# A change to a kernel

A Trainium2 kernel in Tile for eight cores. Each change is traced through the code before it is run; then its result is given, and at the end why.

## The reference

~~~python
import jax, jax.numpy as jnp
from jax import lax
import numpy as np
D_MODEL = 1024
BATCH = 1
SEQ = 1024
DEPTH = 1
HEAD_DIM = 64
N_Q_HEADS = 8
N_KV_HEADS = 2
ATTN_WIDTH = N_Q_HEADS * HEAD_DIM
KV_WIDTH = N_KV_HEADS * HEAD_DIM
CONV_WIDTH = D_MODEL - ATTN_WIDTH
MIX_WIDTH = ATTN_WIDTH + CONV_WIDTH
CONV_KERNEL = 31
WINDOW = 128
BLOCK = 128
ROPE_THETA = 10000.0
EPS = 1e-6
IN_WIDTH = ATTN_WIDTH + 2 * KV_WIDTH + ATTN_WIDTH + 2 * CONV_WIDTH + CONV_WIDTH
kernel_name = "hybrid_swa_sink_conformer_adaln"
def _rms_norm(t, w):
    tf = t.astype(jnp.float32)
    y = tf * lax.rsqrt(jnp.mean(tf * tf, axis=-1, keepdims=True) + EPS)
    return (y * w.astype(jnp.float32)).astype(t.dtype)
def _layer_norm(t, w, b):
    tf = t.astype(jnp.float32)
    mu = jnp.mean(tf, axis=-1, keepdims=True)
    var = jnp.mean(jnp.square(tf - mu), axis=-1, keepdims=True)
    y = (tf - mu) * lax.rsqrt(var + EPS)
    return (y * w.astype(jnp.float32) + b.astype(jnp.float32)).astype(t.dtype)
def _rope_tables(seq_len):
    inv = ROPE_THETA ** (-jnp.arange(0, HEAD_DIM, 2, dtype=jnp.float32) / HEAD_DIM)
    ang = jnp.arange(seq_len, dtype=jnp.float32)[:, None] * inv[None, :]
    return jnp.cos(ang), jnp.sin(ang)
def _apply_rope(t, cos, sin):
    tf = t.astype(jnp.float32)
    t1, t2 = jnp.split(tf, 2, axis=-1)
    c_, s_ = cos[None, :, None, :], sin[None, :, None, :]
    return jnp.concatenate([t1 * c_ - t2 * s_, t2 * c_ + t1 * s_], axis=-1).astype(t.dtype)
def _sliding_window_sink_attention(q, k, v, sinks):
    B, S, _, dh = q.shape
    nb = S // BLOCK
    G = N_Q_HEADS // N_KV_HEADS
    qb = q.reshape(B, nb, BLOCK, N_KV_HEADS, G, dh)
    def band(t):
        tb = t.reshape(B, nb, BLOCK, N_KV_HEADS, dh)
        prev = jnp.concatenate([jnp.zeros_like(tb[:, :1]), tb[:, :-1]], axis=1)
        return jnp.concatenate([prev, tb], axis=2)
    kb, vb = band(k), band(v)
    s = jnp.einsum('bnqhgd,bnkhd->bnhgqk', qb, kb,
                   preferred_element_type=jnp.float32) * (dh ** -0.5)
    qi = jnp.arange(BLOCK)[:, None]
    kj = jnp.arange(2 * BLOCK)[None, :]
    dist = qi + BLOCK - kj
    local = (dist >= 0) & (dist < WINDOW)
    exists = (jnp.arange(nb)[:, None, None] > 0) | (kj[None] >= BLOCK)
    mask = local[None] & exists
    s = jnp.where(mask[None, :, None, None], s, -jnp.inf)
    sink = sinks.astype(jnp.float32).reshape(1, 1, N_KV_HEADS, G, 1, 1)
    m = jnp.maximum(jnp.max(s, axis=-1, keepdims=True), sink)
    p = jnp.exp(s - m)
    p = p / (jnp.sum(p, axis=-1, keepdims=True) + jnp.exp(sink - m))
    o = jnp.einsum('bnhgqk,bnkhd->bnqhgd', p.astype(v.dtype), vb)
    return o.reshape(B, S, N_Q_HEADS * dh)
def _conformer_conv(u, conv_w, conv_b, ln_w, ln_b):
    a, g = jnp.split(u, 2, axis=-1)
    z = a * jax.nn.sigmoid(g)
    z = lax.conv_general_dilated(
        z, conv_w[:, None, :], window_strides=(1,),
        padding=[(CONV_KERNEL - 1, 0)],
        dimension_numbers=('NWC', 'WIO', 'NWC'),
        feature_group_count=CONV_WIDTH) + conv_b
    z = _layer_norm(z, ln_w, ln_b)
    return jax.nn.silu(z)
def setup_float32(seed: int = 0) -> dict:
    key = jax.random.key(0)
    ks = jax.random.split(key, 16)
    f32 = jnp.float32
    n = lambda k, shape, s: jax.random.normal(k, shape, f32) * s
    return {
        "x": n(ks[0], (BATCH, SEQ, D_MODEL), 1.0),
        "c": n(ks[1], (BATCH, D_MODEL), 1.0),
        "w_ada": n(ks[2], (DEPTH, D_MODEL, 3 * D_MODEL), 0.5 * D_MODEL ** -0.5),
        "b_ada": n(ks[3], (DEPTH, 3 * D_MODEL), 0.02),
        "norm_w": 1.0 + n(ks[4], (DEPTH, D_MODEL), 0.02),
        "w_in": n(ks[5], (DEPTH, D_MODEL, IN_WIDTH), D_MODEL ** -0.5),
        "q_norm_w": 1.0 + n(ks[6], (DEPTH, HEAD_DIM), 0.02),
        "k_norm_w": 1.0 + n(ks[7], (DEPTH, HEAD_DIM), 0.02),
        "sinks": n(ks[8], (DEPTH, N_Q_HEADS), 0.5),
        "conv_w": n(ks[9], (DEPTH, CONV_KERNEL, CONV_WIDTH), CONV_KERNEL ** -0.5),
        "conv_b": n(ks[10], (DEPTH, CONV_WIDTH), 0.02),
        "ln_w": 1.0 + n(ks[11], (DEPTH, CONV_WIDTH), 0.02),
        "ln_b": n(ks[12], (DEPTH, CONV_WIDTH), 0.02),
        "w_out": n(ks[13], (DEPTH, MIX_WIDTH, D_MODEL), MIX_WIDTH ** -0.5),
    }
def reference_float32(x, c, w_ada, b_ada, norm_w, w_in, q_norm_w, k_norm_w, sinks,
              conv_w, conv_b, ln_w, ln_b, w_out):
    B, S, _ = x.shape
    cos, sin = _rope_tables(S)
    c_act = jax.nn.silu(c)
    splits = (ATTN_WIDTH,
              ATTN_WIDTH + KV_WIDTH,
              ATTN_WIDTH + 2 * KV_WIDTH,
              2 * ATTN_WIDTH + 2 * KV_WIDTH,
              2 * ATTN_WIDTH + 2 * KV_WIDTH + 2 * CONV_WIDTH)
    for l in range(DEPTH):
        shift, scale, gate = jnp.split(c_act @ w_ada[l] + b_ada[l], 3, axis=-1)
        h = _rms_norm(x, norm_w[l]) * (1.0 + scale[:, None, :]) + shift[:, None, :]
        proj = h @ w_in[l]
        q, k, v, gate_a, u, gate_b = jnp.split(proj, splits, axis=-1)
        q = q.reshape(B, S, N_Q_HEADS, HEAD_DIM)
        k = k.reshape(B, S, N_KV_HEADS, HEAD_DIM)
        v = v.reshape(B, S, N_KV_HEADS, HEAD_DIM)
        q = _apply_rope(_rms_norm(q, q_norm_w[l]), cos, sin)
        k = _apply_rope(_rms_norm(k, k_norm_w[l]), cos, sin)
        y_a = _sliding_window_sink_attention(q, k, v, sinks[l]) * jax.nn.silu(gate_a)
        y_b = _conformer_conv(u, conv_w[l], conv_b[l], ln_w[l], ln_b[l]) * jax.nn.silu(gate_b)
        y = jnp.concatenate([y_a, y_b], axis=-1) @ w_out[l]
        x = x + gate[:, None, :] * y
    return x
_drawn_inputs = setup_float32
def setup_float32(seed=0):
    import zlib
    import numpy as np
    out = dict(_drawn_inputs(seed))
    spreads = {}
    factors = {'b_ada': 7.04,
     'norm_w': 8.0,
     'q_norm_w': 8.0,
     'k_norm_w': 8.0,
     'sinks': 64.0,
     'conv_b': 26.486,
     'ln_w': 39.335,
     'ln_b': 40.595}
    for name, (base, spread) in spreads.items():
        noise = np.random.default_rng([zlib.crc32(name.encode()), seed]).standard_normal(out[name].shape)
        drawn = base * np.exp(spread * noise) if base else spread * noise
        out[name] = __import__('jax').numpy.asarray(drawn.astype(out[name].dtype))
    for name, factor in factors.items():
        out[name] = (out[name] * factor).astype(out[name].dtype)
    return out
def setup_inputs():
    return {k: jnp.asarray(v).astype(jnp.bfloat16) for k, v in setup_float32(0).items()}
def reference(**inputs):
    out = reference_float32(**{k: v.astype(jnp.float32) for k, v in inputs.items()})
    return jax.tree.map(lambda v: v.astype(jnp.bfloat16), out)
~~~

## The kernel

This version passes the check below.

~~~python
import contextlib
import numpy as np
import ml_dtypes
from concourse import bass, mybir
from concourse.libnrt import PhysicalAddress, get_dma_mask_from_physical, logical_to_physical_core_id
F32 = mybir.dt.float32
F32R = mybir.dt.float32r
BF16 = mybir.dt.bfloat16
I32 = mybir.dt.int32
ACT = mybir.ActivationFunctionType
ALU = mybir.AluOpType
AX = mybir.AxisListType
S, D, DH = 1024, 1024, 64
KT = D // 128
CK = 31
EPS = 1e-6
NEG = -1.0e30
GROUPS = [list(range(8))]
BF = ml_dtypes.bfloat16
def input_shard_spec():
    return {
        "w_ada": (None, ("core_a", "core_b", "hbm"), None),
        "c": (None, ("core_a", "core_b", "hbm")),
    }
def _tables():
    inv = 10000.0 ** (-np.arange(0, DH, 2, dtype=np.float32) / DH)
    ang = np.arange(S, dtype=np.float32)[:, None] * inv[None, :]
    cs = np.zeros((S + 128, 128), np.float32)
    cs[128:, 0:32] = cs[128:, 32:64] = np.cos(ang)
    cs[128:, 64:96] = -np.sin(ang)
    cs[128:, 96:128] = np.sin(ang)
    qi = np.arange(128)[:, None]
    kj = np.arange(256)[None, :]
    dist = qi + 128 - kj
    ok = (dist >= 0) & (dist < 128)
    m = np.where(ok, 0.0, NEG).astype(np.float32)
    m0 = np.where(ok & (kj >= 128), 0.0, NEG).astype(np.float32)
    tab = np.zeros((8, 128, 384), np.float32)
    flg = np.zeros((8, 128, 4), np.float32)
    masks = np.zeros((8, 128, 2, 256), np.float32)
    for c in range(8):
        rg, g = c // 2, c % 2
        for b in range(3):
            tab[c, :, b * 128 : b * 128 + 128] = cs[rg * 256 + b * 128 : rg * 256 + b * 128 + 128]
        flg[c, :, 0] = 0.0 if rg == 0 else 1.0
        flg[c, :, 1] = 1.0 - g
        flg[c, :, 2] = g
        masks[c, :, 0] = m0 if rg == 0 else m
        masks[c, :, 1] = m
    return tab.reshape(8 * 128, 384), flg.reshape(8 * 128, 4), masks.reshape(8 * 128, 512).astype(BF)
class _InOrder:
    def __init__(self, tc, eng):
        self.tc, self.eng, self.prev = tc, eng, None
    def add(self, i):
        if self.prev is not None:
            self.tc.add_manual_dep(
                i.ins, self.prev.ins.name,
                mybir.DependencyInfo(mybir.DependencyClass.NoSync, mybir.DependencyReason.DATA), reason="issue order",
            )
        self.prev = i
        return i
    def __getattr__(self, name):
        call = getattr(self.eng, name)
        return lambda *a, **k: self.add(call(*a, **k))
def _route(arm, rank):
    me = arm.logical % 8
    base = arm.logical - me
    node = arm.node_id_4
    src = logical_to_physical_core_id(arm.logical, node)
    dst = logical_to_physical_core_id(base + rank, node)
    pa = PhysicalAddress.from_phys(dst, node_id=node)
    mask = get_dma_mask_from_physical(src, dst)
    return dict(pid=pa.pnc, routing_id=pa.rid, dma_engine_mask=mask), bin(mask).count("1")
def kernel(tc, ins, outs):
    nc = tc.nc
    V, SC, G, PE, SY = engines = [_InOrder(tc, e) for e in (nc.vector, nc.scalar, nc.gpsimd, nc.tensor, nc.sync)]
    tab_np, flg_np, mask_np = _tables()
    tab_d = nc.inline_tensor(tab_np, name="percore")
    flg_d = nc.inline_tensor(flg_np, name="flagtab")
    mask_d = nc.inline_tensor(mask_np, name="masktab")
    id_d = nc.inline_tensor(np.eye(128).astype(BF), name="identtab")
    pid = nc.partition_id()
    g = pid % 2
    oth = (pid + 1) % 2
    rg2 = (pid // 2) * 2
    hb = (rg2 + 7) % 8
    x = ins["x"][0]
    w_in = ins["w_in"][0]
    w_out = ins["w_out"][0]
    w_ada = ins["w_ada"][0]
    out = outs[0][0]
    def after(dma, other):
        tc.add_manual_dep(
            dma.ins, other.ins.name,
            mybir.DependencyInfo(mybir.DependencyClass.Sync, mybir.DependencyReason.DATA), reason="hold bulk load",
        )
    with contextlib.ExitStack() as st:
        sb = st.enter_context(tc.sbuf_pool(name="sb", bufs=1))
        ps = st.enter_context(tc.psum_pool(name="ps", bufs=1))
        def T(shape, dt, name):
            return sb.tile(shape, dt, name=name)
        def B(bank, shape, name, dt=F32):
            return ps.tile(shape, dt, tag=f"b{bank}", name=name)
        cvec = T([128, 1], BF16, "cvec")
        ident = T([128, 128], BF16, "ident")
        wada = T([128, 2 * D], BF16, "wada")
        wadg = T([128, D], BF16, "wadg")
        xx = T([128, 3, D], BF16, "xx")
        vec = T([4 * KT, 128], BF16, "vec")
        lvec = T([6, 128], BF16, "lvec")
        cwn = T([CK, 256], BF16, "cwn")
        tab = T([128, 384], F32, "tab")
        flg = T([128, 4], F32, "flg")
        mask = T([128, 2, 256], BF16, "mask")
        wqk = T([128, 5, DH], BF16, "wqk")
        snk = T([128, 4], BF16, "snk")
        wqkv = T([128, KT, 384], BF16, "wqkv")
        wu = [T([128, KT, 256], BF16, f"wu{i}") for i in range(2)]
        wga = T([128, KT, 256], BF16, "wga")
        wgb = T([128, KT, 256], BF16, "wgb")
        wo = T([128, 2, 4, 512], BF16, "wo")
        xh = T([128, 2, 512], BF16, "xh")
        win_v = w_in.rearrange("(k p) c -> p k c", p=128)
        tiny = T([128, 1], F32, "tiny")
        mhalf = T([128, 5], F32, "mhalf")
        V.memset(mhalf[:], -0.5)
        SY.dma_start(out=wada[:, 0:D], in_=w_ada[:, 0:D])
        SC.dma_start(out=cvec[:], in_=ins["c"][0].rearrange("(p k) -> p k", k=1))
        SC.dma_start(out=wada[:, D : 2 * D], in_=w_ada[:, D : 2 * D])
        SC.dma_start(out=ident[:], in_=id_d[:, :])
        SC.activation(out=tiny[:], in_=mhalf[:, 0:1], func=ACT.Tanh)
        SC.dma_start(out=vec[0 : 3 * KT, :], in_=ins["b_ada"][0].rearrange("(k p) -> k p", p=128))
        SC.dma_start(out=vec[3 * KT : 4 * KT, :], in_=ins["norm_w"][0].rearrange("(k p) -> k p", p=128))
        for b in (1, 2, 0):
            blk = (hb, rg2, rg2 + 1)[b]
            SY.dma_start(out=xx[:, b, :], in_=x[bass.ds(blk * 128, 128), :])
        for i in range(2):
            SY.dma_start(out=wqkv[:, 4 * i : 4 * i + 4, 0:256], in_=win_v[:, 4 * i : 4 * i + 4, bass.ds(g * 256, 256)])
        G.dma_start(out=cwn[:], in_=ins["conv_w"][0][:, bass.ds(g * 256, 256)])
        G.dma_start(out=flg[:], in_=flg_d[bass.ds(pid * 128, 128), :])
        for j, nm in ((0, "conv_b"), (2, "ln_w"), (4, "ln_b")):
            G.dma_start(
                out=lvec[j : j + 2, :].rearrange("r (c q) -> r c q", c=2),
                in_=ins[nm][0][bass.ds(g * 256, 256)].rearrange("(c r q) -> r c q", c=2, r=2),
            )
        onesf = T([128, 128], F32, "onesf")
        ones = T([128, 1], BF16, "ones")
        warm = T([128, 512], BF16, "warm")
        V.memset(warm[:], 0.0)
        V.memset(onesf[:], 1.0)
        V.memset(ones[:], 1.0)
        pw = B(0, [128, 512], "pw")
        def dummy(n):
            for _ in range(n):
                PE.matmul(out=pw[:], lhsT=warm[:, 0:128], rhs=warm[:], start=True, stop=True)
        dummy(8)
        every = [T([128, 8, 512], BF16, f"every{b}") for b in range(2)]
        amine = T([128, 16], F32, "amine")
        aall = T([128, 8, 16], F32, "aall")
        gmine = T([128, 8], F32, "gmine")
        gall = T([128, 8, 8], F32, "gall")
        stm = [T([128, 2], F32, f"stm{b}") for b in range(2)]
        sto = [T([128, 2], F32, f"sto{b}") for b in range(2)]
        mixA = [T([128, 2, 128], BF16, f"mixA{b}") for b in range(2)]
        othA = [T([128, 2, 128], BF16, f"othA{b}") for b in range(2)]
        mixC = [T([128, 2, 128], BF16, f"mixC{b}") for b in range(2)]
        othC = [T([128, 2, 128], BF16, f"othC{b}") for b in range(2)]
        cc = st.enter_context(
            tc.collective(
                replica_groups=GROUPS, sems=18,
                shared_outs=[t[:] for t in (aall, gall, *sto, *othA, *othC, *every)],
            )
        )
        sem_a, sem_s, sem_m, sem_c, sem_e = cc.sems[0], cc.sems[1:3], cc.sems[3:5], cc.sems[5:7], [[cc.sems[7 + 4 * b + 2 * c : 9 + 4 * b + 2 * c] for c in range(2)] for b in range(2)]
        sem_l = cc.sems[15:17]
        sem_g = cc.sems[17]
        def pair_send(dst, src, sem):
            for arm in tc.SwitchCoreId([mybir.EngineType.Pool], n=128):
                r, cnt = _route(arm, (arm.logical % 8) ^ 1)
                cc.remote_dma(dst, src, remote_sem=sem, **r)
                cc.wait_inc(sem, cnt, acquire=[dst])
        cth = T([128, 1], F32, "cth")
        cact = T([128, 1], BF16, "cact")
        SC.activation(out=cth[:], in_=cvec[:], func=ACT.Tanh, scale=0.5)
        V.scalar_tensor_tensor(out=cact[:], in0=cth[:], scalar=1.0, in1=cvec[:], op0=ALU.add, op1=ALU.mult)
        ss = T([128, 3, 2], F32, "ss")
        rx = T([128, 3], F32, "rx")
        xn = T([128, 3, D], BF16, "xn")
        xT = T([128, KT, 256], BF16, "xT")
        hT = T([128, KT, 384], BF16, "hT")
        sq = T([128, 3, D], BF16, "sqx")
        vT = T([128, 4 * KT], F32, "vT")
        ada = T([128, 16], F32, "ada")
        lT = T([128, 6], F32, "lT")
        cw = T([128, 2, 32], BF16, "cw")
        id64 = T([128, 64], BF16, "id64")
        psm = B(1, [128, 104], "psm", BF16)
        pada = B(2, [128, 16], "pada")
        def sumsq(b):
            e = D if b == 0 else 512
            SC.activation(out=sq[:, b, 0:e], in_=xx[:, b, 0:e], func=ACT.Square, accum_out=ss[:, b, 0:1])
            if b:
                V.tensor_tensor_reduce(
                    out=sq[:, b, e:D], in0=xx[:, b, e:D], in1=xx[:, b, e:D], scale=1.0, scalar=D * EPS,
                    op0=ALU.mult, op1=ALU.add, accum_out=ss[:, b, 1:2],
                )
                V.tensor_tensor(out=ss[:, b, 0:1], in0=ss[:, b, 0:1], in1=ss[:, b, 1:2], op=ALU.add)
        def power(b):
            if b == 0:
                G.tensor_scalar(out=ss[:, b, 0:1], in0=ss[:, b, 0:1], scalar1=D * EPS, scalar2=None, op0=ALU.add)
            G.tensor_tensor(out=rx[:, b : b + 1], in0=ss[:, b, 0:1], in1=mhalf[:, 0:1], op=ALU.pow)
        def norm(b):
            V.tensor_scalar(out=xn[:, b, :], in0=xx[:, b, :], scalar1=rx[:, b : b + 1], scalar2=32.0, op0=ALU.mult, op1=ALU.mult)
        def transp(b):
            pt = B((5, 3, 4)[b], [128, KT, 128], "ptx", BF16)
            for k in range(KT):
                PE.transpose(out=pt[:, k, :], in_=xn[:, b, k * 128 : k * 128 + 128], identity=ident[:])
            return pt
        V.tensor_tensor(out=id64[:], in0=ident[:, 0:64], in1=ident[:, 64:128], op=ALU.add)
        for j in range(8):
            PE.matmul(out=pada[:, j : j + 1], lhsT=wada[:, j * 128 : j * 128 + 128], rhs=cact[:], start=True, stop=True)
        PE.transpose(out=psm[:, 64:96], in_=vec[:], identity=ident[0 : 4 * KT, 0 : 4 * KT])
        for j in range(8, 16):
            mv_last = PE.matmul(out=pada[:, j : j + 1], lhsT=wada[:, j * 128 : j * 128 + 128], rhs=cact[:], start=True, stop=True)
        for ct in range(2):
            PE.transpose(out=psm[:, 32 * ct : 32 * ct + CK], in_=cwn[:, ct * 128 : ct * 128 + 128], identity=ident[0:CK, 0:CK])
        sumsq(1)
        power(1)
        V.tensor_scalar(out=vT[:, 0:24], in0=psm[:, 64:88], scalar1=0.125, scalar2=None, op0=ALU.mult)
        V.tensor_copy(out=vT[:, 24:32], in_=psm[:, 88:96])
        nwT = vT[:, 24:32]
        V.scalar_tensor_tensor(out=amine[:], in0=pada[:], scalar=0.5, in1=vT[:, 0:16], op0=ALU.mult, op1=ALU.add)
        cc.remote_dma_broadcast_einops(aall[:], amine[:], remote_sem=sem_a, repeat="R p f -> S p R f")
        G.add(cc.last_trigger)
        cc.wait_inc(sem_a, 16, acquire=[aall[:]])
        dummy(4)
        sumsq(2)
        norm(1)
        px1 = transp(1)
        power(2)
        sumsq(0)
        power(0)
        V.tensor_scalar(
            out=cw[:, :, 0:CK], in0=psm[:, 0:64].rearrange("p (c k) -> p c k", c=2)[:, :, 0:CK], scalar1=0.5, scalar2=None, op0=ALU.mult
        )
        norm(2)
        px2 = transp(2)
        SC.copy(out=xT[:, :, 0:128], in_=px1[:])
        s1 = T([128, KT], F32, "s1")
        s1h = T([128, KT], F32, "s1h")
        shh = T([128, KT], F32, "shh")
        V.tensor_reduce(out=ada[:], in_=aall[:].rearrange("p r j -> p j r"), axis=AX.X, op=ALU.add)
        norm(0)
        V.scalar_tensor_tensor(out=s1[:], in0=ada[:, 8:16], scalar=1.0, in1=nwT, op0=ALU.add, op1=ALU.mult)
        V.tensor_copy(out=xT[:, :, 128:256], in_=px2[:])
        px0 = transp(0)
        PE.transpose(out=psm[:, 96:102], in_=lvec[:], identity=ident[0:6, 0:6])
        G.tensor_scalar(out=shh[:], in0=ada[:, 0:8], scalar1=flg[:, 0:1], scalar2=None, op0=ALU.mult)
        G.tensor_scalar(out=s1h[:], in0=s1[:], scalar1=flg[:, 0:1], scalar2=None, op0=ALU.mult)
        dummy(1)
        for i in range(2):
            d0 = SY.dma_start(out=wqkv[:, :, 256 + i * 64 : 320 + i * 64], in_=win_v[:, :, bass.ds(g * 64 + 512 + i * 128, 64)])
            after(d0, mv_last)
        SY.dma_start(out=wqk[:, 0:4, :], in_=ins["q_norm_w"][0:1, :].broadcast_to([4, DH]).partition_broadcast(128))
        SY.dma_start(out=wqk[:, 4, :], in_=ins["k_norm_w"][0].partition_broadcast(128))
        SY.dma_start(out=wu[1][:], in_=win_v[:, :, bass.ds(g * 256 + 1792, 256)])
        SY.dma_start(out=tab[:], in_=tab_d[bass.ds(pid * 128, 128), :])
        SY.dma_start(out=wu[0][:], in_=win_v[:, :, bass.ds(g * 256 + 1280, 256)])
        SY.dma_start(out=wadg[:], in_=w_ada[:, 2 * D : 3 * D])
        SY.dma_start(out=mask[:].rearrange("p a b -> p (a b)"), in_=mask_d[bass.ds(pid * 128, 128), :])
        SY.dma_start(out=snk[:], in_=ins["sinks"][0][bass.ds(g * 4, 4)].partition_broadcast(128))
        SY.dma_start(out=wga[:], in_=win_v[:, :, bass.ds(g * 256 + 768, 256)])
        for o, idx in ((0, g), (1, oth)):
            SY.dma_start(
                out=wo[:, o, 0:2, :], in_=w_out[bass.ds(idx * 256, 256), bass.ds(g * 512, 512)].rearrange("(i p) f -> p i f", p=128),
            )
        SY.dma_start(out=wgb[:], in_=win_v[:, :, bass.ds(g * 256 + 2304, 256)])
        for o, idx in ((0, g), (1, oth)):
            for ct in range(2):
                SY.dma_start(
                    out=wo[64 * ct : 64 * ct + 64, o, 2:4, :],
                    in_=w_out[bass.ds(idx * 256 + 512 + ct * 128, 128), bass.ds(g * 512, 512)].rearrange("(r q) f -> q r f", r=2),
                )
        SY.dma_start(out=xh[:], in_=x[bass.ds(rg2 * 128, 256), bass.ds(g * 512, 512)].rearrange("(b p) f -> p b f", p=128))
        pq = {1: B(6, [128, 256], "pq1"), 2: B(7, [128, 256], "pq2")}
        pkv = B(0, [128, 3, 128], "pkv")
        for k in range(KT):
            V.tensor_scalar(out=hT[:, k, 128:384], in0=xT[:, k, :], scalar1=s1[:, k : k + 1], scalar2=ada[:, k : k + 1], op0=ALU.mult, op1=ALU.add)
            SC.activation(out=hT[:, k, 0:128], in_=px0[:, k, :], func=ACT.Identity, scale=s1h[:, k : k + 1], bias=shh[:, k : k + 1])
            for b in (1, 2):
                PE.matmul(out=pq[b][:], lhsT=hT[:, k, b * 128 : b * 128 + 128], rhs=wqkv[:, k, 0:256], start=k == 0, stop=k == KT - 1)
        for b in (1, 2, 0):
            for k in range(KT):
                PE.matmul(out=pkv[:, b, :], lhsT=hT[:, k, b * 128 : b * 128 + 128], rhs=wqkv[:, k, 256:384], start=k == 0, stop=k == KT - 1)
        V.tensor_copy(out=lT[:], in_=psm[:, 96:102])
        gsum = T([128, 8], F32, "gsum")
        gs = T([128, 4], F32, "gs")
        gdg = T([128, 4, 128], F32, "gdg")
        gbc = T([128, 512], F32, "gbc")
        def gate_send():
            pgv = B(3, [128, 8], "pgv")
            for j in range(8):
                PE.matmul(out=pgv[:, j : j + 1], lhsT=wadg[:, j * 128 : j * 128 + 128], rhs=cact[:], start=True, stop=True)
            V.scalar_tensor_tensor(out=gmine[:], in0=pgv[:], scalar=0.5, in1=vT[:, 16:24], op0=ALU.mult, op1=ALU.add)
            cc.remote_dma_broadcast_einops(gall[:], gmine[:], remote_sem=sem_g, repeat="R p f -> S p R f")
            G.add(cc.last_trigger)
            cc.wait_inc(sem_g, 16, acquire=[gall[:]])
        dg = T([128, 2, CK, 64], BF16, "dg")
        def diag(ct, a, e):
            n = e - a
            G.tensor_tensor(
                out=dg[:, ct, a:e, :], in0=id64[:].unsqueeze(1).broadcast_to([128, n, 64]),
                in1=cw[:, ct, a:e].unsqueeze(2).broadcast_to([128, n, 64]), op=ALU.mult,
            )
        vv = T([128, 3, DH], BF16, "vv")
        kT = T([128, 3, 128], BF16, "kT")
        qT = T([128, 2, 2, 128], BF16, "qT")
        R = {}
        def rope(name, src, n, w, tabs):
            d = R[name] = {k: T([128, n, DH], F32, f"{k}{name}") for k in ("sq", "tw", "ra", "rb")}
            d.update({k: T([128, n], F32, f"{k}{name}") for k in ("rs", "ry")})
            d["rot"] = T([128, n, DH] if n == 4 else [128, n, 2, DH], BF16, f"rot{name}")
            d.update(src=src, n=n, w=w, tabs=tabs)
        for b in (1, 2):
            rope(
                b, pq[b][:].rearrange("p (h d) -> p h d", h=4), 4, wqk[:, 0:4, :],
                lambda a, w, b=b: tab[:, b * 128 + a : b * 128 + a + w].unsqueeze(1).broadcast_to([128, 4, w]),
            )
        rope(
            "k", pkv[:, :, 0:DH], 3, wqk[:, 4:5, :].broadcast_to([128, 3, DH]),
            lambda a, w: tab[:].rearrange("p (b f) -> p b f", b=3)[:, :, a : a + w],
        )
        def rope_sq(b):
            SC.activation(out=R[b]["sq"][:], in_=R[b]["src"], func=ACT.Square)
            if b == "k":
                SC.copy(out=vv[:], in_=pkv[:, :, DH:128])
        def rope_eps(b):
            V.tensor_scalar(out=R[b]["rs"][:], in0=R[b]["rs"][:], scalar1=DH * EPS, scalar2=None, op0=ALU.add)
        def rope_pow(b):
            d = R[b]
            G.tensor_tensor(out=d["ry"][:], in0=d["rs"][:], in1=mhalf[:, 0 : d["n"]], op=ALU.pow)
        def rope_read(b):
            d = R[b]
            tw, tb = d["tw"], d["tabs"]
            V.tensor_tensor(out=tw[:], in0=d["src"], in1=d["w"], op=ALU.mult)
            V.tensor_reduce(out=d["rs"][:], in_=d["sq"][:], axis=AX.X, op=ALU.add)
        def rope_mul(b):
            d = R[b]
            tw, ra, rb, tb = d["tw"], d["ra"], d["rb"], d["tabs"]
            V.tensor_tensor(out=ra[:], in0=tw[:], in1=tb(0, 64), op=ALU.mult)
            rope_eps(b)
            if b == 2:
                glu(1)
            V.tensor_tensor(out=rb[:, :, 0:32], in0=tw[:, :, 32:64], in1=tb(64, 32), op=ALU.mult)
            V.tensor_tensor(out=rb[:, :, 32:64], in0=tw[:, :, 0:32], in1=tb(96, 32), op=ALU.mult)
        def rope_add(b):
            d = R[b]
            V.tensor_tensor(out=d["ra"][:], in0=d["ra"][:], in1=d["rb"][:], op=ALU.add)
        def rope_end(b):
            d = R[b]
            if b == "k":
                V.tensor_tensor(
                    out=d["rot"][:], in0=d["ra"][:].unsqueeze(2).broadcast_to([128, 3, 2, DH]),
                    in1=d["ry"][:].unsqueeze(2).unsqueeze(3).broadcast_to([128, 3, 2, DH]), op=ALU.mult,
                )
            else:
                V.tensor_tensor(out=d["rot"][:], in0=d["ra"][:], in1=d["ry"][:].unsqueeze(2).broadcast_to([128, 4, DH]), op=ALU.mult)
        def rope_transp(b):
            rot = R[b]["rot"]
            n = 3 if b == "k" else 2
            pt = B(7 if b == "k" else 6, [128, n, 128], "ptq", BF16)
            for i in range(n):
                src = rot[:, i].rearrange("p a d -> p (a d)") if b == "k" else rot[:, 2 * i : 2 * i + 2, :].rearrange("p a d -> p (a d)")
                PE.transpose(out=pt[:, i, :], in_=src, identity=ident[:])
            (V.tensor_copy if b == 2 else SC.copy)(out=kT[:] if b == "k" else qT[:, b - 1], in_=pt[:])
        z = T([128, 2, 288], BF16, "z")
        pu = {}
        th = [T([128, 286], F32, f"th{i}") for i in range(2)]
        def proj_u(half, ct, bank):
            p = pu[half, ct] = B(bank, [128, 288], f"pu{half}{ct}")
            for k in range(KT):
                PE.matmul(
                    out=p[:, 0:286], lhsT=wu[half][:, k, ct * 128 : ct * 128 + 128], rhs=hT[:, k, 98:384], start=k == 0, stop=k == KT - 1
                )
            if half == 1:
                SC.activation(out=th[ct][:], in_=p[:, 0:286], func=ACT.Tanh, scale=0.5)
        def glu(ct):
            V.scalar_tensor_tensor(out=z[:, ct, 0:286], in0=th[ct][:], scalar=1.0, in1=pu[0, ct][:, 0:286], op0=ALU.add, op1=ALU.mult)
        sm = T([128, 2, 4, 258], F32, "sm")
        negsink = T([128, 4], F32, "negsink")
        A = {}
        def scores(b):
            d = A[b] = {k: T([128, 4], F32, f"{k}{b}") for k in ("negm", "den", "rden")}
            d["pb"] = T([128, 4, 258], BF16, f"pb{b}")
            d["pT"] = T([128, 4, 2, 128], BF16, f"pT{b}")
            d["psc"] = [B(e, [128, 2, 256], f"psc{e}") for e in range(2)]
            for i in range(2):
                for e in range(2):
                    PE.matmul(
                        out=d["psc"][e][:, i, :], lhsT=qT[e * 64 : e * 64 + 64, b, i, :],
                        rhs=kT[e * 64 : e * 64 + 64, b : b + 2, :].rearrange("p a f -> p (a f)"), start=True, stop=True,
                    )
        def smax(b, hs):
            d = A[b]
            negm, den, pb = d["negm"], d["den"], d["pb"]
            for h in hs:
                V.tensor_tensor_reduce(
                    out=sm[:, b, h, 0:256], in0=d["psc"][h % 2][:, h // 2, :], in1=mask[:, b, :], scale=-8.0, scalar=negsink[:, h : h + 1],
                    op0=ALU.add, op1=ALU.min, accum_out=negm[:, h : h + 1],
                )
                SC.activation(out=pb[:, h, 0:257], in_=sm[:, b, h, 0:257], func=ACT.Exp, scale=-1.0, bias=negm[:, h : h + 1], accum_out=den[:, h : h + 1])
        def soft(b, hs):
            d = A[b]
            h0 = hs[0]
            V.reciprocal(out=d["rden"][:, h0 : h0 + len(hs)], in_=d["den"][:, h0 : h0 + len(hs)])
            for h in hs:
                V.tensor_scalar(out=d["pb"][:, h, 0:256], in0=d["pb"][:, h, 0:256], scalar1=d["rden"][:, h : h + 1], scalar2=None, op0=ALU.mult)
        def ptrans_out(b):
            (V.tensor_copy if b else SC.copy)(out=A[b]["pT"][:], in_=A[b]["ppt"][:])
        def ptrans(b):
            d = A[b]
            ppt = d["ppt"] = B(7, [128, 4, 2, 128], f"ppt{b}", BF16)
            for h in range(4):
                for q in range(2):
                    PE.transpose(out=ppt[:, h, q, :], in_=d["pb"][:, h, q * 128 : q * 128 + 128], identity=ident[:])
        def po_tile(b):
            A[b]["po"] = B((6, 0)[b], [128, 256], f"po{b}")
        def av(b, hs):
            d = A[b]
            po = d["po"][:, 0:256].rearrange("p (i f) -> p i f", i=2)
            for h in hs:
                i, e = h // 2, h % 2
                for q in range(2):
                    PE.matmul(out=po[e * 64 : e * 64 + 64, i, :], lhsT=vv[:, b + q, :], rhs=d["pT"][:, h, q, :], start=q == 0, stop=q == 1)
        zc = [T([128, 2, 128], BF16, f"zc{b}") for b in range(2)]
        zq = [T([128, 2, 128], BF16, f"zq{b}") for b in range(2)]
        pz = []
        def conv(b, k0=0, k1=CK):
            if not pz:
                pz.extend(B(2 + r, [128, 512], f"pz{r}") for r in range(2))
            for k in range(k0, k1):
                for ct in range(2):
                    for r in range(2):
                        PE.matmul(
                            out=pz[r][64 * ct : 64 * ct + 64, b * 128 : b * 128 + 128], lhsT=dg[64 * r : 64 * r + 64, ct, k, :],
                            rhs=z[64 * r : 64 * r + 64, ct, k + 128 * b : k + 128 * b + 128], start=k == 0, stop=k == CK - 1,
                            tile_position=(64 * r, 64 * ct), skip_group_check=True,
                        )
        def conv_out(b, A=False, D=False):
            c0 = b * 128
            if A:
                SC.activation(out=zc[b][:, 0, :], in_=pz[0][:, c0 : c0 + 128], func=ACT.Identity, bias=lT[:, 0:1])
                SC.activation(out=zq[b][:, 0, :], in_=zc[b][:, 0, :], func=ACT.Square)
                return
            if D:
                V.tensor_scalar(out=zc[b][:, 1, :], in0=pz[1][:, c0 : c0 + 128], scalar1=lT[:, 1:2], scalar2=None, op0=ALU.add)
                if b:
                    ln_bcast(0, False)
                V.tensor_tensor(out=zq[b][:, 1, :], in0=zc[b][:, 1, :], in1=zc[b][:, 1, :], op=ALU.mult)
                return
        def stats_out(b):
            pst = pstt[b]
            V.tensor_scalar(out=stm[b][:, 0:1], in0=pst[:, 0:1], scalar1=1.0 / 512, scalar2=None, op0=ALU.mult)
            V.tensor_scalar(out=stm[b][:, 1:2], in0=pst[:, 1:2], scalar1=1.0 / 512, scalar2=EPS / 2, op0=ALU.mult, op1=ALU.add)
        pstt = {}
        def stats(b, out=True):
            pst = pstt[b] = B((7, 1)[b], [128, 2], f"pst{b}")
            for q, src in ((0, zc[b]), (1, zq[b])):
                for r in range(2):
                    PE.matmul(out=pst[:, q : q + 1], lhsT=src[:, r, :], rhs=ones[:], start=r == 0, stop=r == 1)
            if out:
                stats_out(b)
        mv = [T([128, 2], F32, f"mv{b}") for b in range(2)]
        var = [T([128, 1], F32, f"var{b}") for b in range(2)]
        rl = [T([128, 1], F32, f"rl{b}") for b in range(2)]
        ldg = [T([128, 2, 128], F32, f"ldg{b}") for b in range(2)]
        zn = [T([128, 2, 128], F32, f"zn{b}") for b in range(2)]
        zl = [T([128, 2, 128], BF16, f"zl{b}") for b in range(2)]
        def ln_var(b):
            V.tensor_tensor(out=mv[b][:], in0=stm[b][:], in1=sto[b][:], op=ALU.add)
            V.scalar_tensor_tensor(out=var[b][:], in0=mv[b][:, 0:1], scalar=-1.0, in1=mv[b][:, 0:1], op0=ALU.mult, op1=ALU.mult)
            V.tensor_scalar(out=var[b][:], in0=var[b][:], scalar1=mv[b][:, 1:2], scalar2=EPS, op0=ALU.add, op1=ALU.max)
        def ln_pow(b):
            G.tensor_tensor(out=rl[b][:], in0=var[b][:], in1=mhalf[:, 0:1], op=ALU.pow)
        def ln_bcast_mm(b):
            PE.matmul(
                out=pz[1 - b][:, 256:512], lhsT=onesf[:].bitcast(F32R), rhs=ldg[b][:].rearrange("p a f -> p (a f)").bitcast(F32R), start=True, stop=True, skip_group_check=True,
            )
        def ln_bcast(b, mm=True):
            V.tensor_scalar(out=ldg[b][:, 0, :], in0=ident[:], scalar1=rl[b][:], scalar2=None, op0=ALU.mult)
            V.tensor_scalar(out=ldg[b][:, 1, :], in0=ident[:], scalar1=rl[b][:], scalar2=mv[b][:, 0:1], op0=ALU.mult, op1=ALU.mult)
            if mm:
                ln_bcast_mm(b)
        def ln_apply(b):
            plb = pz[1 - b][:, 256:512].rearrange("p (a f) -> p a f", a=2)
            V.tensor_tensor(out=zn[b][:], in0=zc[b][:], in1=plb[:, 0:1, :].broadcast_to([128, 2, 128]), op=ALU.mult)
            V.tensor_tensor(out=zn[b][:], in0=zn[b][:], in1=plb[:, 1:2, :].broadcast_to([128, 2, 128]), op=ALU.subtract)
            for r in range(2):
                SC.activation(out=zl[b][:, r], in_=zn[b][:, r], func=ACT.Silu, scale=lT[:, 2 + r : 3 + r], bias=lT[:, 4 + r : 5 + r])
        def mix_conv(b):
            V.tensor_tensor(out=mixC[b][:], in0=zl[b][:], in1=sgb[:, :, b, :], op=ALU.mult)
        sga = T([128, 2, 2, 128], F32, "sga")
        sgb = T([128, 2, 2, 128], BF16, "sgb")
        pgt = {}
        def gate_a(half, k0=0, k1=KT):
            if "a" not in pgt:
                pgt["a"] = B(5, [128, 2, 256], "pga")
            p = pgt["a"]
            for i in (half,):
                for k in range(k0, k1):
                    PE.matmul(out=p[:, i, :], lhsT=wga[:, k, i * 128 : i * 128 + 128], rhs=hT[:, k, 128:384], start=k == 0, stop=k == KT - 1)
        def gate_b(half, k0=0, k1=KT):
            if "b" not in pgt:
                pgt["b"] = B(4, [128, 2, 256], "pgb")
            p = pgt["b"]
            for i in (half,):
                for k in range(k0, k1):
                    for ct in range(2):
                        c0 = ct * 128 + i * 64
                        PE.matmul(
                            out=p[64 * ct : 64 * ct + 64, i, :], lhsT=wgb[:, k, c0 : c0 + 64], rhs=hT[:, k, 128:384],
                            start=k == 0, stop=k == KT - 1, tile_position=(0, 64 * ct), skip_group_check=True,
                        )
        def silu(n):
            SC.activation(out=(sga if n == "a" else sgb)[:].rearrange("p i b f -> p i (b f)"), in_=pgt[n][:], func=ACT.Silu)
        def mix_attn(b):
            V.tensor_tensor(
                out=mixA[b][:], in0=A[b]["po"][:, 0:256].rearrange("p (i f) -> p i f", i=2), in1=sga[:, :, b, :], op=ALU.mult
            )
        wog = T([128, 2, 4, 512], BF16, "wog")
        def gate_out():
            V.tensor_reduce(out=gsum[:], in_=gall[:].rearrange("p r j -> p j r"), axis=AX.X, op=ALU.add)
            V.tensor_scalar(out=gs[:], in0=gsum[:, 0:4], scalar1=flg[:, 1:2], scalar2=None, op0=ALU.mult)
            V.scalar_tensor_tensor(out=gs[:], in0=gsum[:, 4:8], scalar=flg[:, 2:3], in1=gs[:], op0=ALU.mult, op1=ALU.add)
            V.tensor_tensor(
                out=gdg[:], in0=ident[:].unsqueeze(1).broadcast_to([128, 4, 128]), in1=gs[:].unsqueeze(2).broadcast_to([128, 4, 128]), op=ALU.mult
            )
            pg = B(4, [128, 512], "pg")
            PE.matmul(out=pg[:], lhsT=onesf[:].bitcast(F32R), rhs=gdg[:].rearrange("p k c -> p (k c)").bitcast(F32R), start=True, stop=True)
            SC.copy(out=gbc[:], in_=pg[:])
        def fold(*which):
            for o, i in which:
                G.tensor_tensor(out=wog[:, o, i, :], in0=wo[:, o, i, :], in1=gbc[:], op=ALU.mult)
        out_v = out.rearrange("(rg b p) (g f) -> b p rg g f", b=2, p=128, g=2)
        py = {}
        first, last = (mixA, mixA), (othC, othC)
        def contract(b, l, o, i0):
            if b not in py:
                py[b] = B(4 + b, [128, 512], f"py{b}")
            for i in range(2):
                PE.matmul(
                    out=py[b][:], lhsT=l[b][:, i, :], rhs=wog[:, o, i0 + i, :], start=i == 0 and l is first[b], stop=i == 1 and l is last[b],
                )
        def residual(b):
            V.tensor_tensor(out=every[b][:, 0, :], in0=py[b][:], in1=xh[:, b, :], op=ALU.add)
        def finish(b):
            for arm in tc.SwitchCoreId([mybir.EngineType.Pool, mybir.EngineType.SP], n=128):
                rank = arm.logical % 8
                sent = []
                ev = every[b][:].rearrange("p (rg g) f -> p rg g f", g=2)
                if not rank:
                    nc.sync.dma_start(out=out_v[b][:, 0, 0], in_=ev[:, 0, 0])
                for c in range(2):
                    rows = slice(c * 64, c * 64 + 64)
                    if rank:
                        r, cnt = _route(arm, 0)
                        cc.remote_dma(every[b][rows, rank, :], every[b][rows, 0, :], remote_sem=sem_e[b][c][min(rank // 2, 1)], local_sem=sem_l[b], **r)
                        sent.append(cnt)
                        continue
                    for part, ranks in enumerate((range(1, 2), range(2, 8))):
                        total = 0
                        for k in ranks:
                            src = logical_to_physical_core_id(arm.logical + k, arm.node_id_4)
                            dst = logical_to_physical_core_id(arm.logical, arm.node_id_4)
                            total += bin(get_dma_mask_from_physical(src, dst)).count("1")
                        cc.wait_inc(sem_e[b][c][part], total, acquire=[every[b][rows, ranks[0] : ranks[-1] + 1, :]])
                        if part:
                            nc.sync.dma_start(out=out_v[b][rows, 1:4], in_=ev[rows, 1:4])
                        else:
                            nc.sync.dma_start(out=out_v[b][rows, 0, 1], in_=ev[rows, 0, 1])
                if rank and b:
                    for l in sem_l:
                        cc.wait_inc(l, sum(sent), acquire_for_writing=[every[sem_l.index(l)][:, 0, :]], block_collective=True)
        diag(0, 0, 16)
        diag(1, 0, 16)
        diag(0, 16, CK)
        rope_sq(1)
        rope_sq("k")
        rope_sq(2)
        proj_u(1, 0, 1)
        proj_u(1, 1, 2)
        rope_read(1)
        rope_mul(1)
        rope_pow(1)
        rope_read("k")
        rope_add(1)
        diag(1, 16, CK)
        rope_mul("k")
        rope_pow("k")
        rope_end(1)
        rope_add("k")
        proj_u(0, 0, 4)
        rope_transp(1)
        rope_read(2)
        glu(0)
        rope_end("k")
        SC.activation(out=negsink[:], in_=snk[:], func=ACT.Copy, scale=-1.0)
        for b in range(2):
            SC.activation(out=sm[:, b, :, 256], in_=snk[:], func=ACT.Copy, scale=-1.0)
        proj_u(0, 1, 5)
        gate_send()
        rope_transp("k")
        rope_mul(2)
        rope_pow(2)
        rope_add(2)
        conv(0, 0, 8)
        scores(0)
        conv(0, 8, 24)
        rope_end(2)
        smax(0, (0, 1, 2))
        rope_transp(2)
        conv(0, 24, CK)
        gate_out()
        conv_out(0, A=True)
        smax(0, (3,))
        conv_out(0, D=True)
        gate_a(0, 0, 4)
        scores(1)
        gate_a(0, 4, 8)
        smax(1, (0, 1))
        stats(0)
        fold((0, 0), (0, 1), (1, 0), (1, 1))
        pair_send(sto[0][:], stm[0][:], sem_s[0])
        smax(1, (2, 3))
        SC.activation(out=tiny[:], in_=mhalf[:, 0:1], func=ACT.Silu)
        gate_a(1)
        conv(1)
        soft(0, (0, 1, 2, 3))
        ln_var(0)
        fold((0, 2), (0, 3))
        ln_pow(0)
        conv_out(1, A=True)
        conv_out(1, D=True)
        silu("a")
        ptrans(0)
        ptrans_out(0)
        gate_b(0, 0, 4)
        ln_bcast_mm(0)
        stats(1, False)
        gate_b(0, 4, 8)
        stats_out(1)
        fold((1, 2))
        pair_send(sto[1][:], stm[1][:], sem_s[1])
        gate_b(1)
        po_tile(0)
        av(0, (0, 1, 2, 3))
        ln_apply(0)
        silu("b")
        soft(1, (0, 1, 2, 3))
        ln_var(1)
        fold((1, 3))
        ln_pow(1)
        ptrans(1)
        mix_attn(0)
        mix_conv(0)
        pair_send(othA[0][:], mixA[0][:], sem_m[0])
        pair_send(othC[0][:], mixC[0][:], sem_c[0])
        contract(0, mixA, 0, 0)
        contract(0, mixC, 0, 2)
        ln_bcast(1)
        ptrans_out(1)
        ln_apply(1)
        po_tile(1)
        av(1, (0, 1, 2, 3))
        contract(0, othA, 1, 0)
        contract(0, othC, 1, 2)
        mix_attn(1)
        pair_send(othA[1][:], mixA[1][:], sem_m[1])
        residual(0)
        finish(0)
        mix_conv(1)
        pair_send(othC[1][:], mixC[1][:], sem_c[1])
        contract(1, mixA, 0, 0)
        contract(1, mixC, 0, 2)
        contract(1, othA, 1, 0)
        contract(1, othC, 1, 2)
        residual(1)
        finish(1)
~~~

## The check

Each version is built for the chip and then run in the instruction-level simulator with its race detector on. The run must end, and the outputs must be finite and agree with the reference within bounds. A version can fail by a data race, a semaphore race, a deadlock, NaN or inf, wrong values, a read of memory that it has not written, or a refusal by the build. The simulator fills memory that was never written with NaN and refuses most reads of bytes that still belong to an earlier tile. Tile gives a tile its slot at its first write; tiles of one tag take their slots in the order in which the code first writes them, while other ready work may be reordered; a deadlock over slots is found when the kernel is built. The race detector takes semaphore waits and drains, with what follows from them, as order. Queue order serves between TensorE's matmuls and transposes, except in the row-tile case below; on another engine it does not order a compute instruction's write after an earlier compute instruction's read, whatever the distance. It also counts as data races, when nothing orders them, two engines on one PSUM bank and 32-partition quadrant, reads included; two matmuls from different row tiles of one tiling mode into one bank and quadrant; and two Pool instructions in which different Q7 cores both read or both write the same 16 partitions, the cores being counted from each operand's start partition. A wait on an engine's compute instruction covers its earlier compute instructions. Most reads of SBUF or PSUM bytes last written under another tensor's name are refused, padding included.

## Change 1, to the kernel above

~~~diff
--- before.py
+++ after.py
@@ -124,25 +124,19 @@
         tiny = T([128, 1], F32, "tiny")
         mhalf = T([128, 5], F32, "mhalf")
         V.memset(mhalf[:], -0.5)
+        G.dma_start(out=ident[:], in_=id_d[:, :])
         SY.dma_start(out=wada[:, 0:D], in_=w_ada[:, 0:D])
         SC.dma_start(out=cvec[:], in_=ins["c"][0].rearrange("(p k) -> p k", k=1))
         SC.dma_start(out=wada[:, D : 2 * D], in_=w_ada[:, D : 2 * D])
-        SC.dma_start(out=ident[:], in_=id_d[:, :])
         SC.activation(out=tiny[:], in_=mhalf[:, 0:1], func=ACT.Tanh)
         SC.dma_start(out=vec[0 : 3 * KT, :], in_=ins["b_ada"][0].rearrange("(k p) -> k p", p=128))
         SC.dma_start(out=vec[3 * KT : 4 * KT, :], in_=ins["norm_w"][0].rearrange("(k p) -> k p", p=128))
         for b in (1, 2, 0):
             blk = (hb, rg2, rg2 + 1)[b]
             SY.dma_start(out=xx[:, b, :], in_=x[bass.ds(blk * 128, 128), :])
-        for i in range(2):
-            SY.dma_start(out=wqkv[:, 4 * i : 4 * i + 4, 0:256], in_=win_v[:, 4 * i : 4 * i + 4, bass.ds(g * 256, 256)])
+        SY.dma_start(out=wqkv[:, 0:4, 0:256], in_=win_v[:, 0:4, bass.ds(g * 256, 256)])
         G.dma_start(out=cwn[:], in_=ins["conv_w"][0][:, bass.ds(g * 256, 256)])
         G.dma_start(out=flg[:], in_=flg_d[bass.ds(pid * 128, 128), :])
-        for j, nm in ((0, "conv_b"), (2, "ln_w"), (4, "ln_b")):
-            G.dma_start(
-                out=lvec[j : j + 2, :].rearrange("r (c q) -> r c q", c=2),
-                in_=ins[nm][0][bass.ds(g * 256, 256)].rearrange("(c r q) -> r c q", c=2, r=2),
-            )
         onesf = T([128, 128], F32, "onesf")
         ones = T([128, 1], BF16, "ones")
         warm = T([128, 512], BF16, "warm")
@@ -208,7 +202,7 @@
         def power(b):
             if b == 0:
                 G.tensor_scalar(out=ss[:, b, 0:1], in0=ss[:, b, 0:1], scalar1=D * EPS, scalar2=None, op0=ALU.add)
-            G.tensor_tensor(out=rx[:, b : b + 1], in0=ss[:, b, 0:1], in1=mhalf[:, 0:1], op=ALU.pow)
+            return G.tensor_tensor(out=rx[:, b : b + 1], in0=ss[:, b, 0:1], in1=mhalf[:, 0:1], op=ALU.pow)
         def norm(b):
             V.tensor_scalar(out=xn[:, b, :], in0=xx[:, b, :], scalar1=rx[:, b : b + 1], scalar2=32.0, op0=ALU.mult, op1=ALU.mult)
         def transp(b):
@@ -237,7 +231,7 @@
         sumsq(2)
         norm(1)
         px1 = transp(1)
-        power(2)
+        held = power(2)
         sumsq(0)
         power(0)
         V.tensor_scalar(
@@ -258,9 +252,14 @@
         G.tensor_scalar(out=shh[:], in0=ada[:, 0:8], scalar1=flg[:, 0:1], scalar2=None, op0=ALU.mult)
         G.tensor_scalar(out=s1h[:], in0=s1[:], scalar1=flg[:, 0:1], scalar2=None, op0=ALU.mult)
         dummy(1)
+        after(SY.dma_start(out=wqkv[:, 4:8, 0:256], in_=win_v[:, 4:8, bass.ds(g * 256, 256)]), held)
         for i in range(2):
-            d0 = SY.dma_start(out=wqkv[:, :, 256 + i * 64 : 320 + i * 64], in_=win_v[:, :, bass.ds(g * 64 + 512 + i * 128, 64)])
-            after(d0, mv_last)
+            SY.dma_start(out=wqkv[:, :, 256 + i * 64 : 320 + i * 64], in_=win_v[:, :, bass.ds(g * 64 + 512 + i * 128, 64)])
+        for j, nm in ((0, "conv_b"), (2, "ln_w"), (4, "ln_b")):
+            SY.dma_start(
+                out=lvec[j : j + 2, :].rearrange("r (c q) -> r c q", c=2),
+                in_=ins[nm][0][bass.ds(g * 256, 256)].rearrange("(c r q) -> r c q", c=2, r=2),
+            )
         SY.dma_start(out=wqk[:, 0:4, :], in_=ins["q_norm_w"][0:1, :].broadcast_to([4, DH]).partition_broadcast(128))
         SY.dma_start(out=wqk[:, 4, :], in_=ins["k_norm_w"][0].partition_broadcast(128))
         SY.dma_start(out=wu[1][:], in_=win_v[:, :, bass.ds(g * 256 + 1792, 256)])
~~~

### Trace

1. The hunks, in order.
 - Hunk 1a: the `ident` load moves from the `SC` queue to the head of the `G` queue. It touches `ident` [128,128] BF16.
 - Hunk 1b: the two-trip loop loading `wqkv[:, 4*i : 4*i+4, 0:256]` becomes one load of k tiles 0..3.
 - Hunk 1c: the three `lvec` loads (conv_b, ln_w, ln_b) leave the `G` queue at the top.
 - Hunk 2: `power(b)` returns its last Pool instruction.
 - Hunk 3: `held = power(2)`.
 - Hunk 4: after `dummy(1)`, a load of `wqkv[:, 4:8, 0:256]` on `SY`, tied by `after(..., held)`. The V-column loads lose `after(d0, mv_last)`. The three `lvec` loads reappear here on `SY`, with the same operands.

2. The `ident` load. It is now `G.dma_start(out=ident[:], in_=id_d[:, :])`. Source and destination are both BF16 and 128 by 128, so it neither casts nor transposes, and a plain copy from Pool is legal. Its first reader is `V.tensor_tensor(out=id64[:], in0=ident[:, 0:64], ...)`, later in the text, followed by the PE transposes. The write stands before every read in the code, so the dependency on its completion is recorded. `id_d` is an inline tensor made before it. This place closes.

3. The split of `wqkv`. Does every byte still get written before it is read? Columns 0:256 of k = 0..3 come from the early load, and those of k = 4..7 from `wqkv[:, 4:8, 0:256]`. Columns 256:320 and 320:384 come from the loop with i = 0, 1. The readers are in `for k in range(KT)`, with `rhs=wqkv[:, k, 0:256]`, and then `rhs=wqkv[:, k, 256:384]`. Both stand after hunk 4 in the text. At k = 0 the first load serves, at k = 4 the second, at k = 7 the second. All 8 x 384 columns are covered, and this closes.

4. The tie to `held`. `_InOrder.__getattr__` returns `self.add(call(...))`, and `add` returns `i`, so `power(2)` yields an instruction with `.ins`. `after` then reads `dma.ins` and `other.ins.name`, and both exist. Can the wait close a cycle? `power(2)` on Pool needs `ss[:, 2, 0:1]`, which `sumsq(2)` makes from `xx[:, 2, :]`. That load sits earlier on `SY` than the held DMA.

5. Pool before `power(2)` holds the first loads, the `aall` broadcast with its trigger and `cc.wait_inc(sem_a, 16, ...)`, and `power(1)`. Does that wait need anything from `SY` behind the held load? `amine` needs `pada` and `vT`. `pada` needs `wada` and `cact`; `vT` needs `vec` and `ident`. Those loads are on `SY`, `SC` and `G`, all before the held one. All eight cores run the same order, so every peer also sends `amine` without passing its own held load. No cycle arises here.

6. Dropping `mv_last`. The tie only delayed the V-column loads, as its reason string "hold bulk load" says. The destination columns 256:384 have no earlier reader or writer, so no ordering is lost. `mv_last` is still assigned and merely goes unused. Since the held load precedes these on `SY`, they are issued after it anyway. This closes.

7. The `lvec` loads. The tile is `lvec = T([6, 128], BF16, "lvec")`. What writes it after the change? Only the loop with `SY.dma_start(out=lvec[j : j + 2, :]...)`: j = 0 gives rows 0..1, j = 2 rows 2..3, j = 4 rows 4..5. The shapes are as before, and the queue is legal for a plain BF16 copy. Coverage is complete, so what remains is position in the text.

8. Who reads `lvec`? One line: `PE.transpose(out=psm[:, 96:102], in_=lvec[:], identity=ident[0:6, 0:6])`. It stands directly after `px0 = transp(0)`. The order in the new file is `px0 = transp(0)`, then this transpose, then the two `G.tensor_scalar` lines for `shh` and `s1h`, then `dummy(1)`, then the held `wqkv` load, then the V loads, then the `lvec` loads. The only read comes before all three writes. In the old file the loads stood near the top, well before it.

9. Could the scheduler still put the loads first? Dependencies are recorded per instruction from the access history in code order. When the transpose is traced, `lvec` has no writer, so no read-after-write edge exists. When each `lvec` DMA is traced, the earlier read gives a write-after-read edge: the DMA must follow the transpose. That is the reverse of what is needed, so reordering of ready work cannot rescue it.

10. Are those bytes filled by something else? The pool `sb` has `bufs=1` and each tile has its own name, so `lvec` shares a slot with no tile. No memset or other DMA names it. A slot is given at first write, and at the transpose there has been none. The read is therefore of a tile without written contents: NaN fill, or a tile not yet placed.

11. What would follow: `V.tensor_copy(out=lT[:], in_=psm[:, 96:102])` copies the result, and `lT` feeds the convolution bias in `conv_out` and the scale and bias in `ln_apply`. NaN would reach the outputs through `mixC`. The unwritten read itself comes first, however, at the transpose.

12. Remaining places. The `sumsq`, `norm` and `psm` lines are untouched; `psm` columns 96:102 are written by the same engine as before. The freed Pool queue slots carry no explicit waits in the printed code, so removing the loads strands no increment. Three small tile rows moving to `SY` change no space total.

13. Weighing. The held load, the split weights and the moved identity all close. The `lvec` move does not: its sole reader precedes its sole writers in the code, on every core and on every schedule. No race can be met instead, since the recorded edge orders the DMA after the read. The forecast is a read of never-written memory at the transpose of `lvec`, whether noticed at build or in the simulator, with NaN downstream only as its consequence.

Verdict before the run: it reads memory that it has not written, or goes out of bounds (chance of passing: 2 in 100).

### Result

The version produced NaN or inf.

~~~text
concourse.bass_interp.WorkerFailure: Worker process crashed during simulation: 1 (exit code 1), 2 (exit code 1), 3 (exit code 1), 4 (exit code 1), 5 (exit code 1), 6 (exit code 1), 7 (exit code 1), 8 (exit code 1)
Worker 1 raised bass_rust.NonfiniteError: psm_194 has 768 nan elements, 100%
(The other workers' errors are in this exception's `raised`, and on stderr.)
~~~

## Trying a fix

Steps 8 to 10 found this fault. The 768 NaN elements are the 128 x 6 output of the transpose of `lvec` into `psm[:, 96:102]`, from bytes never written. The transpose must follow all three loads and precede the `lT` copy; moving it keeps the loads late on `SY`.

~~~diff
--- before.py
+++ after.py
@@ -249,5 +249,4 @@
         V.tensor_copy(out=xT[:, :, 128:256], in_=px2[:])
         px0 = transp(0)
-        PE.transpose(out=psm[:, 96:102], in_=lvec[:], identity=ident[0:6, 0:6])
         G.tensor_scalar(out=shh[:], in0=ada[:, 0:8], scalar1=flg[:, 0:1], scalar2=None, op0=ALU.mult)
         G.tensor_scalar(out=s1h[:], in0=s1[:], scalar1=flg[:, 0:1], scalar2=None, op0=ALU.mult)
@@ -292,4 +291,5 @@
             for k in range(KT):
                 PE.matmul(out=pkv[:, b, :], lhsT=hT[:, k, b * 128 : b * 128 + 128], rhs=wqkv[:, k, 256:384], start=k == 0, stop=k == KT - 1)
+        PE.transpose(out=psm[:, 96:102], in_=lvec[:], identity=ident[0:6, 0:6])
         V.tensor_copy(out=lT[:], in_=psm[:, 96:102])
         gsum = T([128, 8], F32, "gsum")
~~~

The transpose now records a dependency on all three `lvec` loads, and the copy to `lT` follows it. `psm` keeps bank 1 longer, but `pu[1, 0]` first writes that bank only in `proj_u(1, 0, 1)`, later in the code. The `SY` loads wait for `power(2)`, which needs nothing behind them. No count or space total changes. The remaining risk is a fault in the held load that the NaN hid, and it looks small. Chance of passing: 92 in 100.

The patched version was refused by the build.

~~~text
[INTERNAL_ERROR] [NCC_INLA001] Unhandled exception with message: === BIR verification failed ===
Reason: Instruction output is consumed by FP32r matmult I-665 but is not rounded to FP32r
Instruction: I-663
Opcode: TensorTensor
Instruction Source: (TensorTensor: I-663)Source Kernel "test_kernel:timed_kernel"File "kernel.py",line 64
~~~

### A second try, on top of the first

The refusal comes from the build, so it neither confirms nor refutes the cure of the NaN at `psm[:, 96:102]`. It names I-663, a TensorTensor whose output FP32r matmult I-665 consumes. Line 64 is only the lambda in `_InOrder`. The one printed `tensor_tensor` whose output an F32R matmul reads is the write of `gdg` in `gate_out`: it writes plain F32, and the matmul into `pg` bitcasts those bytes to F32R without rounding. These lines are untouched by the change and by the first patch. Why the verifier accepted them before is not shown. A repair can give the matmul an operand format that matches its producer. Reading F32 as F32 does so for `gdg` and `onesf` together. `ln_bcast_mm` bitcasts `onesf` and `ldg` in the same way and is mended too.

~~~diff
--- before.py
+++ after.py
@@ -484,5 +484,5 @@
         def ln_bcast_mm(b):
             PE.matmul(
-                out=pz[1 - b][:, 256:512], lhsT=onesf[:].bitcast(F32R), rhs=ldg[b][:].rearrange("p a f -> p (a f)").bitcast(F32R), start=True, stop=True, skip_group_check=True,
+                out=pz[1 - b][:, 256:512], lhsT=onesf[:], rhs=ldg[b][:].rearrange("p a f -> p (a f)"), start=True, stop=True, skip_group_check=True,
             )
         def ln_bcast(b, mm=True):
@@ -536,5 +536,5 @@
             )
             pg = B(4, [128, 512], "pg")
-            PE.matmul(out=pg[:], lhsT=onesf[:].bitcast(F32R), rhs=gdg[:].rearrange("p k c -> p (k c)").bitcast(F32R), start=True, stop=True)
+            PE.matmul(out=pg[:], lhsT=onesf[:], rhs=gdg[:].rearrange("p k c -> p (k c)"), start=True, stop=True)
             SC.copy(out=gbc[:], in_=pg[:])
         def fold(*which):
~~~

No FP32r matmul remains in the printed kernel, so the rounding rule has no consumer to refuse. Each sum has a single nonzero term per column, and full F32 operands keep it at least as exact. Shapes, banks and counts stay: `pg` fills one bank with 512 columns, and `ln_bcast_mm` keeps its 256. What remains open is whether the build accepts the plain F32 form here and whether the simulator meets a further fault behind the `lvec` repair. Both look unlikely. Chance of passing: 83 in 100.

The patched version passed the check.

The run confirms that the two patches together pass; it was not run on a chip. They cure both faults and keep the late loads on `SY`, giving up the F32R form of two matmul lines. No run tested the `ln_bcast_mm` edit alone, and no message named it.

## Why change 1 failed

The rule for `lvec` comes from the code, under Tile's tracking in written order: a read depends only on writes traced before it. Before the change the same loads stood on `G` near the top, ahead of their only reader.

The second rule comes from the build's message: a TensorTensor output that an FP32r matmul consumes has to be rounded to FP32r. A bitcast to F32R on the operand that the matmul reads relabels the bytes and rounds nothing. The matmul into `pg` did this to `gdg`, and the last patch lets it read plain F32. No run shows why the same lines were accepted in the kernel before the change, so no line of the change is proven to have set that refusal off.

On a chip (not run) harm follows from the code for the first fault: the transpose would take whatever bytes SBUF held, and `lT` would carry them as convolution bias and layer-norm weight and bias, which no later line replaces.

The trace in hindsight. Step 8 decided the first fault, and step 9 holds: reordering cannot help. The result settles step 10's alternative: the tile was read as NaN fill.

Step 5 is false where it treats `cc.wait_inc(sem_a, 16, ...)` as held by Pool ahead of `power(2)`: without `block_collective=True` it executes nothing and holds no engine. The absence of a cycle stands, and the patched version ended its run.

Step 12 is false in "Three small tile rows": three loads fill six rows of `lvec`.

Steps 1, 6 and 8 are false where they call the loads of `wqkv` columns 256:384 V loads: i = 0 brings the K columns into 256:320, and only i = 1 brings V into 320:384. What they say of the order is not affected.

Step 13 and the verdict name the right place but the wrong kind of report: the run ended on the NaN in the transpose's own output, not on a refused read of unwritten memory. The trace did not foresee the build's refusal over FP32r, which showed after the first patch.

To carry over. When a load is moved later in a Tile kernel, find every reader of its tile and check that the load still precedes the first one in the code, because a read traced before the write gets no dependency on it.
